# A change to a kernel

A Trainium2 kernel in raw Bass. Each change is traced through the code before it is run; then its result is given, and at the end why.

## The inputs

From the reference program:

~~~python
D_MODEL = 1024
BATCH = 1
SEQ = 512
DEPTH = 1
GRID_W = 64
CTX_LEN = 256
N_HEADS_NA = 8
HEAD_DIM_NA = 64
WIN_H = 8
WIN_W = 16
NA_QCOLS = 16
NA_KCOLS = 32
N_HEADS_MLA = 8
MLA_Q_RANK = 768
MLA_KV_RANK = 256
MLA_NOPE_DIM = 64
MLA_ROPE_DIM = 32
MLA_V_DIM = 64
D_FF = 2816
ROPE_BASE = 10000.0
RMS_EPS = 1e-6
ATTN_QBLOCK = 128
N_MOD = 9
HALF_STEP = 0.5
NA_WIDTH = N_HEADS_NA * HEAD_DIM_NA
MLA_QK_DIM = MLA_NOPE_DIM + MLA_ROPE_DIM
IN_SPLITS = (NA_WIDTH, 2 * NA_WIDTH, 3 * NA_WIDTH, 3 * NA_WIDTH + MLA_Q_RANK,
             3 * NA_WIDTH + MLA_Q_RANK + MLA_KV_RANK,
             3 * NA_WIDTH + MLA_Q_RANK + MLA_KV_RANK + MLA_ROPE_DIM)
IN_COLS = IN_SPLITS[-1] + 2 * D_MODEL
PLE_DIM = 256
ML_HEADS = 4
ML_DQK = 128
ML_DV = 256
ML_CONV = 4
ML_CHUNK = 64
SW_Q_HEADS = 16
SW_KV_HEADS = 4
SW_HEAD_DIM = 64
SW_WINDOW = 128
D_FF_2 = 4 * D_MODEL
EPS = 1e-6
ML_QK_W = ML_HEADS * ML_DQK
ML_V_W = ML_HEADS * ML_DV
SW_Q_W = SW_Q_HEADS * SW_HEAD_DIM
def setup_inputs(seed=0):
    out = dict(first_inputs(seed))
    for name, value in second_inputs(seed + 1).items():
        if name != "x":
            out[name + "_2"] = value
    return out
def setup_inputs(seed=0):
    import zlib
    import numpy as np
    out = dict(_drawn_inputs(seed))
    spreads = {}
    factors = {'norm_g': 4.601,
     'b_gate': 3.954,
     'g_q_lora': 8.0,
     'g_kv_lora': 8.0,
     'rpb': 8.0,
     'mlstm_norm_g_2': 4.099,
     'sinks_2': 36.306,
     'norm_ple_g_2': 35.088}
    for name, (base, spread) in spreads.items():
        noise = np.random.default_rng([zlib.crc32(name.encode()), seed]).standard_normal(out[name].shape)
        drawn = base * np.exp(spread * noise) if base else spread * noise
        out[name] = jnp.asarray(drawn.astype(out[name].dtype))
    for name, factor in factors.items():
        out[name] = (out[name] * factor).astype(out[name].dtype)
    return out
~~~

## The kernel

This version passes the check below. Parts that the changes do not touch are left out, as marked.

~~~python
from contextlib import ExitStack
import numpy as np
import concourse.bass as bass
from concourse import mybir
F32 = mybir.dt.float32
ALU = mybir.AluOpType
ACT = mybir.ActivationFunctionType
AX = mybir.AxisListType
P = 128
D = 1024
KC = D // P
S = 512
CTX = 256
T = S + CTX
# ... lines 15 to 17 left out
GRID_W, GRID_H = 64, 8
N_BLK, Q_COLS, K_COLS, WIN_W = 4, 16, 32, 16
K_START = [min(max(j * Q_COLS - WIN_W // 2, 0), GRID_W - K_COLS) for j in range(N_BLK)]
NA_HEADS, NA_D = 8, 64
ML_Q_RANK, ML_KV_RANK, NOPE, ROPE, V_D = 768, 256, 64, 32, 64
QK_D = NOPE + ROPE
QR, KVR = ML_Q_RANK // P, ML_KV_RANK // P
FF = 2816 // P
FF2 = 4 * D // P
RPB_H, RPB_W = 15, 31
BIAS_W = K_COLS + Q_COLS
X_HEADS, X_DK, X_DV = 4, 128, 256
SW_HEADS, SW_KV, SW_D, SW_W = 16, 4, 64, 128
RING = 4
UNIT = 16 * P
# ... lines 33 to 64 left out
HALF = S // 2
PHASE = 8
UP2 = [SEQ["up2a"] + f if f < 16 else SEQ["up2c"] + f - 16 for f in range(FF)]
# ... lines 68 to 93 stand in the diff
        out[name] = at
        at += n
    return out, at
PARAM, N_PARAM = _places([("b_ada", 2 * N_MOD * KC), ("norm_g", 2 * 6 * KC), ("b_gate", 2 * KC), ("g_q", QR),
# ... lines 98 to 103 left out
NA_S = (0, 1, 6)
SCALE1, SCALE2, SCALE3, GATE1, GATE2, GATE3 = range(6)
OG_IN = ((2,), (3, 4), (5,), (6, 7))
def build(nc, xT, cB, w_ada, params, consts, weights, rpb, pT, out):
    with ExitStack() as ctx:
        def sb(name, n):
            return ctx.enter_context(nc.sbuf_tensor(name, [P, n], F32))
        def sem(name):
            return ctx.enter_context(nc.semaphore(name))
        def view(t, at, a, b):
            return t[:, at:at + a * b].rearrange("p (a b) -> p a b", a=a)
        bank = ctx.enter_context(nc.psum_tensor("banks", [P, 8, 512], F32))
        x_t = sb("residual", KC * T)
        h_t = sb("normed", KC * T)
        big = sb("big", 20736)
        ring = sb("weight_ring", RING * UNIT)
        sq_t = sb("scratch_a", 2 * T)
        tmp_t = sb("scratch_b", 2 * T)
# ... lines 122 to 124 left out
        bias_t = sb("rpb_rows", NA_HEADS * GRID_H * BIAS_W)
# ... lines 126 to 130 left out
        bm_t = sb("bias_mask", 2 * 256)
        p_sb = sb("p_embed", 2 * S)
        X = view(x_t, 0, KC, T)
        H = view(h_t, 0, KC, T)
        SQ = view(sq_t, 0, 2, T)
        TMP = view(tmp_t, 0, 2, T)
# ... lines 137 to 147 left out
        def con(name, i, n, rows=P):
            return cst[0:rows, CONST[name] + i:CONST[name] + i + n]
        ident, ones = con("ident", 0, P), con("ones", 0, P)
        eps = par("eps")
        HID = view(big, 0, FF, T)
        QA = view(big, 0, 4, S)
        KA = view(big, 2048, 4, T)
        VA = view(big, 5120, 4, N_BLK * 256 + CTX)
        CQ = view(big, 10240, QR, S)
        CKV = view(big, 13312, KVR, T)
        KR = big[:, 14848:14848 + T]
        VN = view(big, 15616, 10, 512)
        KM = view(big, 2048, NA_HEADS, T)
        OM = view(big, 8192, 4, S)
        QM = view(big, 15616, NA_HEADS, S)
        VM = view(big, 10240, 6, 512)
# ... lines 164 to 172 stand in the diff
            return [bias_t[:, (5 * s + i) * HALF:(5 * s + i + 1) * HALF] for i in range(5)]
        QK = view(big, 0, 8, S)
        VX = view(big, 4096, 4, 1024)
        QS = view(big, 8192, 8, S)
        KS = view(big, 12288, SW_KV, S)
        VS = view(big, 14336, 4, 256)
        YA = view(big, 15360, 8, S)
# ... lines 180 to 184 left out
        unit_begun = sem("unit_begun")
        inputs_landed, rpb_landed, stored = sem("inputs_landed"), sem("rpb_landed"), sem("output_stored")
        N_LOADS = 4
        dve_c = sem("dve_chain")
        def stages(count, name, *signals):
            shared = {s: sem(f"{name}_{s}") for s in signals}
            return [dict(shared, base=i * KC, turn=i) for i in range(count)]
        def st(name, *signals):
            return stages(1, name, *signals)[0]
        ada = st("ada", "c_landed", "silu", "landed0", "landed1", "landed2", "landed3", "pair_landed0", "pair_landed1", "done", "got")
# ... lines 195 to 205 stand in the diff
        ana = st("att_na", "s", "bias", "biased", "max", "exp", "norm", "t", "tc", "pv", "oc")
        amla = st("att_mla", "s", "max", "exp", "norm", "t", "tc", "pv", "oc")
        asw = st("att_sw", "s", "biased", "max", "exp", "norm", "t", "tc", "pv", "oc")
# ... lines 209 to 214 left out
        gate = st("gates", "pre", "exp", "lf", "soft", "rows", "cols", "ready")
        ml = st("mlstm", "bcast", "minus_m", "diag", "e", "s", "w", "used", "acc", "floor", "num", "sq", "ssq", "root", "head")
        og = st("ogate", "done", "act", "gate", "free")
# ... lines 218 to 223 stand in the diff
            return rows.rearrange("p (r w) -> p r w", w=GRID_W)[:, :, first:first + K_COLS]
        def q_blocks(b):
            dst = QA[:, b, :].rearrange("p (j r c) -> p r j c", j=N_BLK, r=GRID_H)
# ... lines 227 to 232 left out
        def slot(n, at=0, k=UNIT):
            base = (n % RING) * UNIT + at
            return ring[:, base:base + k]
        def zones(v):
            return [bank[:, 3 * (v % 2) + i, 0:HALF] for i in range(3)]
# ... lines 238 to 241 left out
        def _(sp):
# ... lines 243 to 250 left out
            def load_pair(n, part, o, half, at, tiles):
# ... lines 252 to 254 left out
                dst = slot(n, 0, src.shape[0] * tiles * P).rearrange("p (u f) -> p u f", u=src.shape[0])
# ... lines 256 to 281 left out
        def _(pe):
            def begin(n, i=0):
                pe.wait_ge(landed[n % RING], i * 16 + 16 * (n // RING + 1))
            def mm(o, w, r, start, stop, first=False):
                ins = nc.tensor.matmul(o, w, r, start=start, stop=stop)
                if first:
                    ins.then_inc(unit_begun, 1)
                return ins
            def sum_squares(g, k, parts, banks, count=KC):
                pe.wait_ge(g["sq"], g["base"] + k + 1)
                for (a, b, _), n in zip(parts, banks):
                    last = nc.tensor.matmul(bank[:, n, 0:b - a], ones, SQ[:, k % 2, a:b],
                                            start=(k == 0), stop=(k == count - 1))
                return last
# ... lines 296 to 309 left out
            def out_chunks(g, free, n, i, o0, tiles, rhs, parts, per_unit, sums=None, peel=False):
                unit = -1
                for j in range(2):
                    if not (peel):
                        pe.wait_ge(free, o0 + (g["base"] + j - 1))
                    for t in range(tiles):
                        at = j * tiles + t
                        new = at // per_unit != unit
                        unit = at // per_unit
                        if new:
                            begin(n + unit, i)
                        for a, b, c in parts:
# ... lines 322 to 384 stand in the diff
                nc.tensor.matmul(bank[:, 6, :], ones, SQA[:, S:2 * S], start=False, stop=False)
                pe.wait_ge(g["done"], 4 * g["turn"] + 4)
                nc.tensor.matmul(bank[:, 6, :], ones, SQB[:, 0:S], start=False, stop=False)
                nc.tensor.matmul(bank[:, 6, :], ones, SQB[:, S:2 * S], start=False, stop=True).then_inc(g["used"], 1)
            def out_projection(g, free, name, tiles, rhs, parts, per_unit, sums):
                units = 2 * tiles // per_unit
                out_chunks(g, free, SEQ[name], 0, 0, tiles, rhs, parts, per_unit, sums, peel=True)
                if units == RING:
                    rounds(pe, 1, KC // 2, lambda i: out_chunks(g, free, SEQ[name], i, 2 * i, tiles, rhs, parts,
                                                                per_unit, sums))
                else:
# ... lines 396 to 402 stand in the diff
                    if o >= 2:
                        pe.wait_ge(g["free"], g["base"] + o - 1)
                    for q, rows in ((0, branch_a), (1, branch_b)):
# ... lines 406 to 577 left out
                      mla_values, 2, (4, 5), 2, 4)
            pe.wait_ge(amla["oc"], NA_HEADS)
            merged(mrg1, "merge1", 4, QA, OM)
# ... lines 581 to 592 stand in the diff
                n = SEQ["qk_m"] + b // 2
                if b % 2 == 0:
                    begin(n)
                if b >= 4:
                    pe.wait_ge(conv["mixed"], b - 3)
                for k in range(KC):
                    if b == 0:
                        pe.wait_ge(nmix["ready"], k + 1)
# ... lines 601 to 674 left out
            for h in range(X_HEADS):
# ... lines 676 to 701 left out
                for v in range(2):
                    pe.wait_ge(ml["sq"], 2 * h + v + 1)
# ... lines 704 to 706 left out
                    og_chunk(b)
            pe.wait_ge(ml["root"], X_HEADS)
            pe.wait_ge(og["act"], 8)
# ... lines 710 to 723 stand in the diff
                n = SEQ["ple"] + o
                s = o % 2
                begin(n)
                if o >= 2:
                    pe.wait_ge(ple["free"], o - 1)
                for k in range(KC):
                    if o == 0:
                        pe.wait_ge(nple["ready"], nple["base"] + k + 1)
# ... lines 732 to 740 left out
        def _(act):
# ... lines 742 to 754 left out
            def root(g, parts, banks, signal, features):
# ... lines 756 to 779 left out
            def down_out(g, o, j, parts, peeled):
# ... lines 781 to 786 left out
                for a, b, c in parts:
                    dst = H[:, o, a:b] if isinstance(o, int) else \
# ... lines 789 to 791 left out
            def down(g, parts):
# ... lines 793 to 797 left out
            def fast_snap(v):
                s1 = tmps(v % 2)[0]
                act.wait_ge(prod, 7 * v + 1)
# ... lines 801 to 821 stand in the diff
                    if m >= 1:
                        squares(v0, m - 1, rows, g)
                squares(v0, 3, rows, g)
            def squares(v0, m, rows, g):
                act.wait_ge(took, 5 * (v0 + m + 1))
# ... lines 827 to 872 left out
            def proj_out(b):
# ... lines 874 to 881 left out
                dst = KR[0:m, :] if b == 20 else (KA if b < 8 else CKV)[:, b % 4 if b < 12 else b - 18, :]
# ... lines 883 to 917 left out
            for h in range(NA_HEADS):
                act.wait_ge(gen["k"], h + 1)
                A(KM[0:NOPE, h, 0:S], bank[0:NOPE, 2 * (h % 2), :], ACT.Copy)
                A(KM[0:NOPE, h, S:T], bank[0:NOPE, 2 * (h % 2) + 1, 0:CTX], ACT.Copy).then_inc(gen["kc"], 1)
# ... lines 922 to 927 left out
            act.wait_ge(amla["pv"], NA_HEADS * 4)
            merge_gates(mrg1, True)
            act.wait_ge(mrg1["free"], KC)
# ... lines 931 to 945 stand in the diff
            norm(nmix, LAT, None)
            for b in range(8):
                act.wait_ge(conv["mixed"], b + 1)
                A(QK[:, b, :], TMP5[:, b % 2, :], ACT.Silu).then_inc(conv["ready"], 1)
            for b in range(0, 20, 2):
                act.wait_ge(prj2["done"], b + 1)
                if b < 8:
                    A(VX[:, 0:2, (b // 2) * 256:(b // 2 + 1) * 256],
                      bank[:, b % 4, :].rearrange("p (t n) -> p t n", t=2), ACT.Copy).then_inc(prj2["act"], 1)
# ... lines 955 to 1012 left out
                A(OG[b], OG[b], ACT.Sigmoid).then_inc(og["gate"], 1)
            act.wait_ge(ml["head"], X_HEADS)
            merge_gates(mrg2, False)
# ... lines 1016 to 1032 stand in the diff
                if o < KC:
                    act.wait_ge(ple["done"], o + 1)
                    if o >= 2:
                        act.wait_ge(nfin["xnew"], nfin["base"] + o - 1)
                    A(TMP5[:, o % 2, :], bank[:, 2 * (o % 2), :], ACT.Sigmoid).then_inc(ple["gate"], 1)
                if o >= 1:
                    k = o - 1
                    act.wait_ge(nfin["xnew"], nfin["base"] + k + 1)
                    if k >= 2:
                        act.wait_ge(nfin["sq_used"], nfin["base"] + k - 1)
# ... lines 1043 to 1045 left out
        def _(dve):
            V = nc.vector
            chain = [0]
# ... lines 1049 to 1052 left out
            def mark(ins):
                chain[0] += 1
                ins.then_inc(dve_c, 1)
                return chain[0]
            def norm(g, parts, scale, shifted):
                dve.wait_ge(g["root"], g["turn"] + len(parts))
                width = parts[-1][1]
# ... lines 1060 to 1064 left out
            def post_norm(g, parts, gate_row):
                dve.wait_ge(g["y_root"], len(parts))
                width = parts[-1][1]
# ... lines 1068 to 1100 left out
            def ada_add(m, n, acc):
                if isinstance(m, int):
                    dst, bias = mods_t[:, m:m + n], par("b_ada", m, n)
                else:
                    dst, bias = mods_t[:, bass.ds(m, n)], prm[:, bass.ds(m + PARAM["b_ada"], n)]
# ... lines 1106 to 1113 left out
            def product(g, f, j, parts):
                def hid(a, b):
                    return HID[:, f, a:b] if isinstance(f, int) else \
                        HID[:, bass.ds(f, 1), a:b].rearrange("p o t -> p (o t)")
                n = len(parts)
                dve.wait_ge(g["act"], n * f + 1)
                if n == 2:
                    V.tensor_tensor(hid(0, S), TMP[:, j, 0:S], bank[:, 3 * j + 1, :], ALU.mult)
                    dve.wait_ge(g["act"], n * f + 2)
                    V.tensor_tensor(hid(S, T), TMP[:, j, S:T], bank[:, 3 * j + 2, CTX:2 * CTX],
# ... lines 1124 to 1143 stand in the diff
                dve.wait_ge(dve_c, chain[0])
                dve.wait_ge(prod, 7 * v + 2)
                dve.wait_ge(snap, v + 1)
                V.tensor_tensor(u2, zb, s1, ALU.add).then_inc(took, 1)
                dve.wait_ge(prod, 7 * v + 4)
                V.tensor_tensor(u3, zb, s1, ALU.add).then_inc(took, 1)
                dve.wait_ge(took, 5 * v + 2)
                V.tensor_tensor(last22, zc, u3, ALU.add).then_inc(took, 1)
                dve.wait_ge(took, 5 * v + 3)
            def fast_c21(v, dst):
                dve.wait_ge(prod, 7 * v + 6)
                V.tensor_tensor(dst, zones(v)[1], tmps(v % 2)[0], ALU.add).then_inc(took, 1)
# ... lines 1156 to 1161 stand in the diff
                if f >= 2:
                    dve.wait_ge(hid, f - 1)
                fast_heads(v, x22)
                fast_c21(v, u3)
                dve.wait_ge(took, 5 * v + 4)
# ... lines 1167 to 1175 stand in the diff
                dve.wait_ge(took, 5 * v + 5)
# ... lines 1177 to 1182 stand in the diff
                fast_c12(v, Y2[:, o, :])
            def down_add(v, o, old1, old2, new1, new2):
                _, u2, u3, x22, _ = tmps(v % 2)
                fast_heads(v, x22)
                link(V.tensor_tensor(u2, u2, old2[:, o, :], ALU.add))
                mark(V.tensor_tensor(new2[:, o + 1, :], x22, old2[:, o + 1, :], ALU.add))
                dve.wait_ge(prod, 7 * v + 5)
                mark(V.tensor_tensor(new1[:, o, :], zones(v)[0], old1[:, o, :], ALU.add))
                fast_c21(v, u3)
                dve.wait_ge(took, 5 * v + 4)
                mark(V.tensor_tensor(new1[:, o + 1, :], u3, old1[:, o + 1, :], ALU.add))
                fast_c12(v, new2[:, o, :])
# ... lines 1195 to 1202 stand in the diff
                def body(i):
                    for j in range(2):
                        residual_add(g, done, 2 * i + j, j)
                rounds(dve, 0, KC // 2, body)
            def merge(g, dst):
                for o in range(KC):
                    s = o % 2
                    dve.wait_ge(g["gate"], 2 * (g["base"] + o) + 1)
                    mark(V.tensor_tensor(SQ5[:, s, :], SQ5[:, s, :], bank[:, 4 * s + 2, :], ALU.mult))
                    dve.wait_ge(g["gate"], 2 * (g["base"] + o) + 2)
# ... lines 1213 to 1255 left out
            dve.wait_ge(ada["got"], 1 + KC + 28)
            mark(gate_coef(GATE1, 2, 0.5, 1))
            mark(scale_coef(SCALE2, 4, 2))
# ... lines 1259 to 1264 stand in the diff
            for b in range(1, 21, 2):
                dve.wait_ge(proj["done"], b + 1)
                s = b % 3
                if b < 4:
                    dst, src = q_blocks(b)
                    V.tensor_scalar(dst, src, NA_D ** -0.5, None, ALU.mult).then_inc(proj["dve"], 1)
                elif 8 <= b < 12:
                    for dst, src in v_blocks(b):
                        ins = V.tensor_copy(dst, src)
                    ins.then_inc(proj["dve"], 1)
                elif 12 <= b < 18:
                    V.tensor_copy(CQ[:, b - 12, :], bank[:, 2 * s, :]).then_inc(proj["dve"], 1)
                else:
                    dst = (KA if b < 8 else CKV)[:, b % 4 if b < 12 else b - 18, :]
# ... lines 1279 to 1283 left out
            def na_maxima(u):
                dve.wait_ge(ana["bias"], u + 1)
                ins = V.tensor_tensor(bank[:, NA_S[u % 3], 0:256], bank[:, NA_S[u % 3], 0:256],
# ... lines 1287 to 1297 left out
            def na_take(h):
                e = NA_D * (h % 2)
                dst = QA[e:e + NA_D, h // 2, :].rearrange("p (r j c) -> p j r c", r=GRID_H, j=N_BLK)
# ... lines 1301 to 1333 left out
            def mla_maxima(u):
                s = u % 2
                V.tensor_reduce(stat_col(u, 0), bank[:, 2 * s:2 * s + 2, :].rearrange("p a b -> p (a b)")[:, 0:T],
                                AX.X, ALU.max, negate=True).then_inc(amla["max"], 1)
            def mla_take(h):
                e = V_D * (h % 2)
# ... lines 1340 to 1370 stand in the diff
            norm(nmix, LAT, plain("mix_g"), False)
            for b in range(8):
                dve.wait_ge(conv["raw"], b + 1)
                if b >= 2:
                    dve.wait_ge(conv["ready"], b - 1)
                acc = TMP5[:, b % 2, :]
                link(V.tensor_scalar(acc, bank[:, b % 4, :], par("conv", 4 * b + 3), None, ALU.mult))
                for back in range(1, 4):
                    ins = V.scalar_tensor_tensor(acc[:, back:S], bank[:, b % 4, 0:S - back],
# ... lines 1380 to 1383 left out
            for b in range(1, 20, 2):
# ... lines 1385 to 1391 left out
                elif b == 17:
                    for q in range(4):
                        ins = V.tensor_copy(KS[64 * (q // 2):64 * (q // 2) + 64, 2 + q % 2, :],
# ... lines 1395 to 1405 left out
            def sw_maxima(u):
                s, pair, lo = u % 2, u // 4, (P if u % 4 == 0 else 0)
                rows = bank[:, 2 * s:2 * s + 2, lo:256]
# ... lines 1409 to 1436 left out
            V.tensor_tensor(ROWS[0:4, 4, :], ROWS[0:4, 3, :], ROWS[0:4, 5, :], ALU.add).then_inc(gate["rows"], 1)
            dve.wait_ge(gate["cols"], 1)
            V.tensor_copy(ACOL, bank[:, 7, 0:16].rearrange("p (c h) -> p c h", c=4)).then_inc(gate["ready"], 1)
            for h in range(X_HEADS):
# ... lines 1441 to 1466 left out
                for v in range(2):
                    ins = V.scalar_tensor_tensor(YA[:, 2 * h + v, :], YA[:, 2 * h + v, :], par("mlstm_g", 2 * h + v),
# ... lines 1469 to 1471 left out
                ins.then_inc(ml["head"], 1)
            for b in range(8):
                dve.wait_ge(og["gate"], b + 1)
                if b == 0:
                    dve.wait_ge(ml["head"], X_HEADS)
                V.tensor_tensor(YA[:, b, :], YA[:, b, :], OG[b], ALU.mult).then_inc(og["free"], 1)
            merge(mrg2, MR2)
# ... lines 1479 to 1511 stand in the diff
            for o in range(KC):
                s = o % 2
                dve.wait_ge(ple["gate"], o + 1)
                V.tensor_tensor(TMP5[:, s, :], TMP5[:, s, :], bank[:, 2 * s + 1, :], ALU.mult).then_inc(ple["free"], 1)
                dve.wait_ge(ple["free"], o + 1)
                V.tensor_tensor(X[:, o, 0:S], X[:, o, 0:S], TMP5[:, s, :], ALU.add).then_inc(nfin["xnew"], 1)
            norm(nfin, LAT, plain("final_g"), False)
        @block.gpsimd
        def _(pool):
            for k in range(0, 2 * KC, 4):
                at = (k + KC) % (2 * KC)
# ... lines 1523 to 1537 left out
            for u in range(NA_HEADS * N_BLK):
# ... lines 1539 to 1541 left out
                at = K_START[j] - Q_COLS * j + Q_COLS
                nc.gpsimd.tensor_tensor(bm_t[:, 256 * (u % 2):256 * (u % 2) + 256].rearrange("p (a k) -> p a k", a=8),
                                        BIAS[:, h, :, at:at + K_COLS], con("na_mask", j * K_COLS, K_COLS).unsqueeze(1)
# ... lines 1545 to 1552 stand in the diff
                    pool.wait_ge(prod, 7 * (v - 1))
                T(w[2], a11, a21, ALU.subtract).then_inc(sums_c, 1)
                T(w[0], a21, a22, ALU.add)
                pool.wait_ge(sums_c, 2 * v + 1)
                T(w[1], a22, w[2], ALU.subtract).then_inc(sums_c, 1)
                pool.wait_ge(sums_c, 2 * v + 2)
                T(w[3], a12, w[1], ALU.subtract).then_inc(sums, 1)
# ... lines 1560 to 1572 left out
def _weights(i):
    out = np.zeros((N_UNITS, P, UNIT), np.float32)
    def put(name, units):
        units = units.reshape(units.shape[0], P, -1)
# ... lines 1577 to 1581 left out
    def down(w):
# ... lines 1583 to 1647 left out
        at = NOPE + axis * 2 * half
# ... lines 1649 to 1699 left out
~~~

## The check

Each version is built for the chip and then run in the instruction-level simulator with its race detector on. The run must end, and the outputs must be finite and agree with the reference within bounds. A version can fail by a data race, a semaphore race, a deadlock, NaN or inf, wrong values, a read of memory that it has not written, or a refusal by the build. The simulator fills memory that was never written with NaN and refuses most reads of bytes that still belong to an earlier tile. The race detector takes semaphore waits and drains, with what follows from them, as order. Queue order serves between TensorE's matmuls and transposes, except in the row-tile case below; on another engine it does not order a compute instruction's write after an earlier compute instruction's read, whatever the distance. It also counts as data races, when nothing orders them, two engines on one PSUM bank and 32-partition quadrant, reads included; two matmuls from different row tiles of one tiling mode into one bank and quadrant; and two Pool instructions in which different Q7 cores both read or both write the same 16 partitions, the cores being counted from each operand's start partition. A wait on an engine's compute instruction covers its earlier compute instructions. Most reads of SBUF or PSUM bytes last written under another tensor's name are refused, padding included.

## Change 1, to the kernel above

~~~diff
--- before.py
+++ after.py
@@ -68,26 +68,32 @@
 UP3 = [SEQ["up3a"] + j if j < 8 else SEQ["up3b"] + j - 8 if j < 12 else SEQ["up3c"] + j - 12 for j in range(16)]
 DOWN2 = [SEQ["down2a"], SEQ["down2b"], SEQ["down2c"]]
 DOWN3 = [SEQ["down3a"], SEQ["down3b"], SEQ["down3c"], SEQ["down3d"]]
-FFN2 = [("up", 0, 8), ("up", 8, 16), ("down", 0, 4), ("up", 16, 22), ("down", 1, 4), ("down", 2, 3)]
-FFN3 = [("up", 0, 4), ("up", 4, 8), ("down", 0, 4), ("up", 8, 12), ("down", 1, 4), ("up", 12, 16), ("down", 2, 4),
-        ("down", 3, 4)]
-V_FFN2, V_FFN3 = 0, FF + 12
-V_UP2 = [0, 8, 20]
-V_DOWN2 = [16, 26, 30]
-V_UP3 = [34, 38, 46, 54]
-V_DOWN3 = [42, 50, 58, 62]
-V_END = 66
+FAST = []
+def _fast(n, kp, copied):
+    FAST.append((n, kp, copied))
+    return len(FAST) - 1
+def _ups(units, a, b):
+    return {f: _fast(units[f], 4, True) for f in range(a, b)}
+def _downs(units, i, kp, copied):
+    return [_fast(units[i] + m, kp, copied) for m in range(4)]
+V_UP2 = _ups(UP2, 1, 16)
+V_DOWN2 = [_downs(DOWN2, 0, 4, True)]
+V_UP2.update(_ups(UP2, 16, FF))
+V_DOWN2 += [_downs(DOWN2, 1, 4, False), _downs(DOWN2, 2, 3, False)]
+V_FFN3 = len(FAST)
+V_UP3 = _ups(UP3, 1, 8)
+V_DOWN3 = [_downs(DOWN3, 0, 4, False)]
+V_UP3.update(_ups(UP3, 8, 12))
+V_DOWN3.append(_downs(DOWN3, 1, 4, False))
+V_UP3.update(_ups(UP3, 12, 16))
+V_DOWN3 += [_downs(DOWN3, 2, 4, False), _downs(DOWN3, 3, 4, False)]
+V_END = len(FAST)
+TOTALS_2 = [6 + 4 * n for n in (0, 4, 8, 11)]
+TOTALS_3 = [TOTALS_2[-1] + 6 + 4 * n for n in (0, 4, 8, 12, 16)]
 def unit_of(v):
-    for name, starts, units, per in (("UP2", V_UP2, UP2, 8), ("UP3", V_UP3, UP3, 4)):
-        for i, at in enumerate(starts):
-            if at <= v < at + per and per * i + v - at < len(units):
-                return units[per * i + v - at], 4
-    for starts, units in ((V_DOWN2, DOWN2), (V_DOWN3, DOWN3)):
-        for i, at in enumerate(starts):
-            if at <= v < at + 4:
-                return units[i] + v - at, 3 if (units is DOWN2 and i == 2) else 4
+    return FAST[v][0:2]
 def copied_upto(v):
-    return sum(1 for u in range(v + 1) if not any(at <= u < at + 4 for at in V_DOWN2[1:] + V_DOWN3))
+    return sum(1 for u in range(v + 1) if FAST[u][2])
 def _places(columns):
     at, out = 0, {}
     for name, n in columns:
@@ -164,9 +170,22 @@
         PM = view(big, 13312, 3, T)
         MR1 = view(big, 2048, KC, S)
         HR = [view(big, 0, PHASE, S), view(big, 4096, PHASE, S)]
-        HT = view(big, 8192, 4, 4 * HALF)
-        TH = view(big, 12288, 4, 4 * HALF)
+        HT = [view(big, 8192, 3, 4 * HALF), view(big, 11264, 2, 4 * HALF)]
+        TH = view(big, 13312, 3, 4 * HALF)
         SUMS = [big[:, 16384:18432], big[:, 18432:20480]]
+        def row_sum(buffer, rows, i, p, n=1):
+            if buffer < 2 and i == 0:
+                return rows[:, 2 * p:2 * (p + n):2, HALF:S]
+            if buffer == 2 and i == 0:
+                t, at = (bias_t, 10 * HALF) if p < 2 else (bm_t, 0)
+            elif buffer == 1 and i == 3:
+                t, at = (sq_t, 2 * S) if p < 2 else (tmp_t, 2 * S)
+            else:
+                t, at = None, 0
+            if t is not None:
+                return t[:, at + p % 2 * HALF:at + (p % 2 + n) * HALF].rearrange("p (k t) -> p k t", k=n)
+            block = (HT + [TH])[buffer][:, i - 1, :]
+            return block[:, p * HALF:(p + n) * HALF].rearrange("p (k t) -> p k t", k=n)
         Y1, Y2 = H[:, :, S:S + HALF], X[:, :, S:S + HALF]
         SQA, SQB = sq_t[:, 0:2 * S], tmp_t[:, 0:2 * S]
         def tmps(s):
@@ -195,11 +214,11 @@
         p_landed = sem("p_landed")
         up1 = st("up1", "done", "act", "free")
         down1, out1 = stages(2, "sublayer", "done", "free", "sq", "sq_used")
-        out2 = st("add", "done")
+        out2 = dict(st("add", "done"), base=KC)
         n0 = st("norm_0", "sq", "sq_used", "root", "scaled", "ready")
         na, nb = (st(f"norm_{n}", "y_root", "xnew", "sq", "sq_used", "root", "scaled", "ready") for n in ("a", "b"))
-        nmix = st("norm_mix", "y_root", "xnew", "sq", "sq_used", "root", "ready")
-        nmlp, nfin = stages(2, "norm_late", "xnew", "sq", "sq_used", "root", "ready")
+        nmix, nmlp, nfin = stages(3, "norm_late", "xnew", "sq", "sq_used", "root", "ready")
+        nmix["y_root"] = sem("norm_mix_y_root")
         nple = st("norm_ple", "root", "ready")
         proj = st("proj", "done", "act", "dve")
         vt = st("vt", "done", "act", "dve")
@@ -218,6 +237,7 @@
         sums, sums_c, prod = sem("weight_sums"), sem("weight_sums_chain"), sem("fast_products")
         snap, c11, took = sem("first_copied"), sem("c11_taken"), sem("products_taken")
         silued, hid, hts = sem("second_gate"), sem("hidden_done"), sem("row_sums")
+        first_done, first_act = sem("first_unit_done"), sem("first_unit_act")
         sq2, sq3 = stages(2, "squares", "done", "added", "used")
         block = ctx.enter_context(nc.Block())
         def grid_cols(rows, first):
@@ -322,63 +342,67 @@
                             last = mm(bank[:, 2 * j + c, 0:b - a], slot(n + unit, (at % per_unit) * P, P),
                                       rhs[:, t, a:b], t == 0, t == tiles - 1, new and c == 0)
                     last.then_inc(g["done"], 1)
-                    if sums and not (peel and j == 0):
+                    if sums and sums[0] is not g and not (peel and j == 0):
                         sg, banks = sums
                         pe.wait_ge(sg["sq"], o0 + (sg["base"] + j))
                         for (a, b, _), q in zip(parts, banks):
                             last = nc.tensor.matmul(bank[:, q, 0:b - a], ones, SQ[:, 1 - j, a:b],
                                                     start=(peel and j == 1), stop=False)
                         last.then_inc(sg["sq_used"], 1)
-            def fast(v, rows, t, rows_sem=None, rows_at=0, t_at=None):
+            def fast(v, rows, buffer, totals=None, freed=None):
                 n, kp = unit_of(v)
                 za, zb, zc = zones(v)
-                a = [slot(n, i * kp * P, kp * P) for i in range(4)]
                 w = [SUMS[v % 2][:, i * kp * P:(i + 1) * kp * P] for i in range(4)]
-                def product(z, stationary, moving, opens):
+                def raw(m, j):
+                    return lambda p: slot(n, (m * 2 * kp + 2 * p + j) * P, P)
+                def total(i):
+                    return lambda p: w[i][:, p * P:(p + 1) * P]
+                def rows_raw(j, l):
+                    return lambda p: rows[:, 2 * p + j, l * HALF:(l + 1) * HALF]
+                def rows_total(i):
+                    return lambda p: row_sum(buffer, rows, i, p)[:, 0, :]
+                def product(z, stationary, moving, opens, begins=False):
                     for p in range(kp):
-                        last = nc.tensor.matmul(z, stationary[:, p * P:(p + 1) * P], moving[:, p, :],
+                        last = nc.tensor.matmul(z, stationary(p), moving(p),
                                                 start=opens and p == 0, stop=p == kp - 1, skip_group_check=True)
+                        if begins and p == 0:
+                            last.then_inc(unit_begun, 1)
                     return last.then_inc(prod, 1)
-                def raw(j, l):
-                    return rows[:, j * kp:(j + 1) * kp, l * HALF:(l + 1) * HALF]
-                def total(i):
-                    return t[:, i, 0:kp * HALF].rearrange("p (k t) -> p k t", k=kp)
                 begin(n)
                 if v >= 2:
                     pe.wait_ge(c11, copied_upto(v - 2))
                     pe.wait_ge(took, 5 * (v - 1))
-                for p in range(kp):
-                    if rows_sem is not None:
-                        pe.wait_ge(rows_sem, rows_at + p)
-                    last = mm(za, a[0][:, p * P:(p + 1) * P], raw(0, 0)[:, p, :], p == 0, p == kp - 1, p == 0)
-                last.then_inc(prod, 1)
+                if freed is not None:
+                    pe.wait_ge(hid, freed)
+                product(za, raw(0, 0), rows_raw(0, 0), True, True)
                 pe.wait_ge(sums, v + 1)
-                if t_at is not None:
-                    pe.wait_ge(hts, t_at + 2)
-                product(zb, w[1], total(1), True)
-                product(zc, w[0], total(0), True)
-                if t_at is not None:
-                    pe.wait_ge(hts, t_at + 3)
+                if totals is not None:
+                    pe.wait_ge(hts, totals)
+                product(zb, total(1), rows_total(1), True)
+                product(zc, total(0), rows_total(0), True)
                 pe.wait_ge(took, 5 * v + 1)
-                product(zb, w[2], total(2), False)
+                product(zb, total(2), rows_total(2), False)
                 pe.wait_ge(snap, v + 1)
-                product(za, a[1], raw(1, 0), False)
-                if t_at is not None:
-                    pe.wait_ge(hts, t_at + 4)
+                product(za, raw(0, 1), rows_raw(1, 0), False)
                 pe.wait_ge(took, 5 * v + 2)
-                product(zb, a[3], total(3), False)
+                product(zb, raw(1, 1), rows_total(3), False)
                 pe.wait_ge(took, 5 * v + 3)
-                product(zc, w[3], raw(1, 1), False)
-            def fast_up(vs, normed=None, t_at=None):
+                product(zc, total(3), rows_raw(1, 1), False)
+            def first_up(n, s, g):
+                begin(n)
+                for k in range(KC):
+                    pe.wait_ge(g["ready"], g["base"] + k + 1)
+                    for w in range(2):
+                        last = mm(bank[:, 3 * s + w, :], slot(n, (w * KC + k) * P, P), H[:, k, 0:S], k == 0,
+                                  k == KC - 1, k == 0 and w == 0)
+                last.then_inc(first_done, 1)
+            def fast_up(vs, hidden=None, totals=None):
+                for i, v in enumerate(vs):
+                    fast(v, H, 2, totals if i == 0 else None, hidden if i == 1 else None)
+            def fast_down(vs, i, hidden, totals):
+                pe.wait_ge(hid, hidden)
                 for v in vs:
-                    if normed is not None and v == vs[0]:
-                        fast(v, H, TH, normed["ready"], normed["base"] + 1, t_at)
-                    else:
-                        fast(v, H, TH)
-            def fast_down(v0, i, t, hidden, t_at):
-                pe.wait_ge(hid, hidden)
-                for v in range(v0, v0 + 4):
-                    fast(v, HR[i % 2], t, t_at=t_at if v == v0 else None)
+                    fast(v, HR[i % 2], i % 2, totals)
             def squares_total(g):
                 pe.wait_ge(g["added"], 2 * g["turn"] + 2)
                 nc.tensor.matmul(bank[:, 6, :], ones, SQA[:, 0:S], start=True, stop=False)
@@ -396,7 +420,16 @@
                     for i in range(1, KC // 2):
                         out_chunks(g, free, SEQ[name] + units * i, 0, 2 * i, tiles, rhs, parts, per_unit, sums)
                 sg, banks = sums
-                sum_squares(sg, KC - 1, parts, banks).then_inc(sg["sq_used"], 1)
+                if sg is g:
+                    pe.wait_ge(sg["sq_used"], sg["base"] + KC - 1)
+                    for (a, b, _), q in zip(parts, banks):
+                        nc.tensor.matmul(bank[:, q, 0:b - a], ones, TMP[:, 0, a:b], start=True, stop=False)
+                    pe.wait_ge(sg["sq"], sg["base"] + KC)
+                    for (a, b, _), q in zip(parts, banks):
+                        last = nc.tensor.matmul(bank[:, q, 0:b - a], ones, SQ[:, 1, a:b], start=False, stop=True)
+                    last.then_inc(sg["sq_used"], 1)
+                else:
+                    sum_squares(sg, KC - 1, parts, banks).then_inc(sg["sq_used"], 1)
             def merged(g, name, per_branch, branch_a, branch_b, rows_ready=None):
                 for o in range(KC):
                     s = o % 2
@@ -581,12 +614,12 @@
             pe.wait_ge(mrg1["free"], KC)
             out_projection(out1, out1["free"], "out1", KC, MR1, LAT, 16, (out1, (4, 5)))
             norm_sums(nb, LAT)
-            fast_up(range(0, 8), nb, 0)
-            fast_up(range(8, 16))
-            fast_down(16, 0, HT, 8, 4)
-            fast_up(range(20, 26))
-            fast_down(26, 1, HT, 16, 8)
-            fast_down(30, 2, TH, 22, 12)
+            first_up(UP2[0], (V_UP2[1] + 1) % 2, nb)
+            fast_up([V_UP2[f] for f in range(1, 16)], 1, TOTALS_2[0])
+            fast_down(V_DOWN2[0], 0, 8, TOTALS_2[1])
+            fast_up([V_UP2[f] for f in range(16, FF)])
+            fast_down(V_DOWN2[1], 1, 16, TOTALS_2[2])
+            fast_down(V_DOWN2[2], 2, 22, TOTALS_2[3])
             squares_total(sq2)
             norm_sums(nmix, LAT)
             for b in range(8):
@@ -710,14 +743,14 @@
             merged(mrg2, "merge2", 8, YA, QS, og["free"])
             pe.wait_ge(mrg2["free"], 2 * KC)
             out_projection(out2, nmlp["xnew"], "out2", KC, MR2, LAT, 16, (nmlp, (6,)))
-            fast_up(range(34, 38), nmlp, 16)
-            fast_up(range(38, 42))
-            fast_down(42, 0, HT, 26, 20)
-            fast_up(range(46, 50))
-            fast_down(50, 1, HT, 30, 24)
-            fast_up(range(54, 58))
-            fast_down(58, 2, HT, 34, 28)
-            fast_down(62, 3, TH, 38, 32)
+            first_up(UP3[0], (V_UP3[1] + 1) % 2, nmlp)
+            fast_up([V_UP3[j] for j in range(1, 8)], FF + 1, TOTALS_3[0])
+            fast_down(V_DOWN3[0], 0, FF + 4, TOTALS_3[1])
+            fast_up([V_UP3[j] for j in range(8, 12)])
+            fast_down(V_DOWN3[1], 1, FF + 8, TOTALS_3[2])
+            fast_up([V_UP3[j] for j in range(12, 16)])
+            fast_down(V_DOWN3[2], 2, FF + 12, TOTALS_3[3])
+            fast_down(V_DOWN3[3], 3, FF + 16, TOTALS_3[4])
             squares_total(sq3)
             pe.wait_ge(p_landed, 16)
             for o in range(KC):
@@ -801,21 +834,31 @@
                 if v >= 2:
                     act.wait_ge(took, 5 * (v - 1))
                 A(s1, zones(v)[0], ACT.Copy).then_inc(snap, 1)
+            def first_up2(s):
+                act.wait_ge(first_done, 1)
+                A(bias_t[:, 5 * s * HALF:(5 * s + 2) * HALF], bank[:, 3 * s, :], ACT.Silu).then_inc(first_act, 1)
+            def first_up3(s):
+                act.wait_ge(first_done, 2)
+                for w in range(2):
+                    A(HR[0][:, w, :], bank[:, 3 * s + w, :], ACT.Relu).then_inc(first_act, 1)
             def up2_units(vs):
                 for v in vs:
                     u2, g1 = tmps(v % 2)[1], tmps(v % 2)[4]
+                    if v == V_UP2[1] + 1:
+                        act.wait_ge(hid, 1)
                     fast_snap(v)
                     act.wait_ge(prod, 7 * v + 5)
                     A(g1, zones(v)[0], ACT.Silu).then_inc(c11, 1)
                     act.wait_ge(took, 5 * (v + 1))
                     A(u2, u2, ACT.Silu).then_inc(silued, 1)
-            def up3_units(v0, i):
+            def up3_units(js, i):
                 if i >= 2:
-                    act.wait_ge(prod, 7 * (V_DOWN3[i - 2] + 4))
-                for j in range(4):
-                    fast_snap(v0 + j)
-                    act.wait_ge(prod, 7 * (v0 + j) + 5)
-                    A(HR[i % 2][:, 2 * j, 0:HALF], zones(v0 + j)[0], ACT.Copy).then_inc(c11, 1)
+                    act.wait_ge(prod, 7 * (V_DOWN3[i - 2][3] + 1))
+                for j in js:
+                    v = V_UP3[j]
+                    fast_snap(v)
+                    act.wait_ge(prod, 7 * v + 5)
+                    A(HR[i % 2][:, 2 * (j % 4), 0:HALF], zones(v)[0], ACT.Copy).then_inc(c11, 1)
             def last_down(v0, rows, g):
                 for m in range(4):
                     fast_snap(v0 + m)
@@ -931,15 +974,16 @@
             down(out1, LAT)
             post_norm(nb, out1, LAT)
             norm(nb, LAT, 6)
-            up2_units(range(0, 16))
-            for v in range(16, 20):
+            first_up2((V_UP2[1] + 1) % 2)
+            up2_units([V_UP2[f] for f in range(1, 16)])
+            for m, v in enumerate(V_DOWN2[0]):
                 fast_snap(v)
                 act.wait_ge(prod, 7 * v + 5)
-                A(Y1[:, 2 * (v - 16), :], zones(v)[0], ACT.Copy).then_inc(c11, 1)
-            up2_units(range(20, 26))
-            for v in range(26, 30):
+                A(Y1[:, 2 * m, :], zones(v)[0], ACT.Copy).then_inc(c11, 1)
+            up2_units([V_UP2[f] for f in range(16, FF)])
+            for v in V_DOWN2[1]:
                 fast_snap(v)
-            last_down(30, H, sq2)
+            last_down(V_DOWN2[2][0], H, sq2)
             act.wait_ge(sq2["used"], 1)
             root(nmix, LAT, (6,), nmix["y_root"], D)
             norm_squares(nmix, S, 1)
@@ -1016,17 +1060,18 @@
             act.wait_ge(mrg2["free"], 2 * KC)
             norm_squares(nmlp, S, 1)
             norm(nmlp, LAT, None)
-            up3_units(34, 0)
-            up3_units(38, 1)
-            for v in range(42, 46):
+            first_up3((V_UP3[1] + 1) % 2)
+            up3_units(range(1, 4), 0)
+            up3_units(range(4, 8), 1)
+            for v in V_DOWN3[0]:
                 fast_snap(v)
-            up3_units(46, 2)
-            for v in range(50, 54):
+            up3_units(range(8, 12), 2)
+            for v in V_DOWN3[1]:
                 fast_snap(v)
-            up3_units(54, 3)
-            for v in range(58, 62):
+            up3_units(range(12, 16), 3)
+            for v in V_DOWN3[2]:
                 fast_snap(v)
-            last_down(62, X, sq3)
+            last_down(V_DOWN3[3][0], X, sq3)
             act.wait_ge(sq3["used"], 2)
             root(nple, LAT, (6,), nple["root"], D)
             for o in range(KC + 1):
@@ -1124,20 +1169,31 @@
                                     ALU.mult).then_inc(g["free"], 1)
                 else:
                     V.tensor_tensor(hid(0, S), TMP[:, j, 0:S], bank[:, 3 * j + 1, :], ALU.mult).then_inc(g["free"], 1)
-            def row_sums(dst, rows, kp):
-                def raw(j, l):
-                    return rows[:, j * kp:(j + 1) * kp, l * HALF:(l + 1) * HALF]
+            row_sums_done = [0]
+            def row_sums_of(buffer, rows, groups):
+                def raw(j, l, p, n):
+                    return rows[:, 2 * p + j:2 * (p + n):2, l * HALF:(l + 1) * HALF]
+                def each(i, a, b):
+                    for p, n in groups(i):
+                        V.tensor_tensor(row_sum(buffer, rows, i, p, n), a(p, n), b(p, n),
+                                        ALU.subtract).then_inc(hts, 1)
+                        row_sums_done[0] += 1
+                    return row_sums_done[0]
                 def total(i):
-                    return dst[:, i, 0:kp * HALF].rearrange("p (k t) -> p k t", k=kp)
-                at = row_sums_done[0]
-                V.tensor_tensor(total(0), raw(0, 1), raw(0, 0), ALU.subtract).then_inc(hts, 1)
-                dve.wait_ge(hts, at + 1)
-                V.tensor_tensor(total(1), raw(1, 1), total(0), ALU.subtract).then_inc(hts, 1)
-                V.tensor_tensor(total(2), raw(1, 1), raw(0, 1), ALU.subtract).then_inc(hts, 1)
-                dve.wait_ge(hts, at + 2)
-                V.tensor_tensor(total(3), raw(1, 0), total(1), ALU.subtract).then_inc(hts, 1)
-                row_sums_done[0] += 4
-            row_sums_done = [0]
+                    return lambda p, n: row_sum(buffer, rows, i, p, n)
+                at = each(2, lambda p, n: raw(1, 1, p, n), lambda p, n: raw(0, 1, p, n))
+                if buffer < 2:
+                    dve.wait_ge(hts, at)
+                at = each(0, lambda p, n: raw(0, 1, p, n), lambda p, n: raw(0, 0, p, n))
+                dve.wait_ge(hts, at)
+                at = each(1, lambda p, n: raw(1, 1, p, n), total(0))
+                dve.wait_ge(hts, at)
+                each(3, lambda p, n: raw(1, 0, p, n), total(1))
+            def pair_sums(i, p):
+                dve.wait_ge(dve_c, chain[0])
+                row_sums_of(i % 2, HR[i % 2], lambda i: [(p, 1)])
+            def all_sums():
+                row_sums_of(2, H, lambda i: [(0, 4)] if i > 1 else [(0, 2), (2, 2)])
             def fast_heads(v, last22):
                 s1, u2, u3, _, _ = tmps(v % 2)
                 _, zb, zc = zones(v)
@@ -1156,6 +1212,21 @@
             def fast_c12(v, dst):
                 dve.wait_ge(prod, 7 * v + 7)
                 return V.tensor_tensor(dst, zones(v)[2], tmps(v % 2)[1], ALU.add).then_inc(took, 1)
+            def first_up2(s):
+                dst = HR[0][:, 0, :]
+                dve.wait_ge(first_act, 1)
+                V.tensor_tensor(dst, bias_t[:, 5 * s * HALF:(5 * s + 2) * HALF], bank[:, 3 * s + 1, :],
+                                ALU.mult).then_inc(hid, 1)
+            def first_up3(s):
+                for w in range(2):
+                    dst = HR[0][:, w, :]
+                    dve.wait_ge(first_act, 2 + w)
+                    ins = V.tensor_tensor(dst, dst, bank[:, 3 * s + w, :], ALU.mult)
+                    if w == 0:
+                        mark(ins)
+                ins.then_inc(hid, 1)
+                dve.wait_ge(hid, FF + 1)
+                pair_sums(0, 0)
             def up2_unit(v, f):
                 _, u2, u3, x22, g1 = tmps(v % 2)
                 dst = HR[f // PHASE % 2][:, f % PHASE, :]
@@ -1167,9 +1238,13 @@
                 dve.wait_ge(c11, copied_upto(v))
                 mark(V.tensor_tensor(dst[:, 0:HALF], u3, g1, ALU.mult))
                 fast_c12(v, u2)
-                dve.wait_ge(silued, f + 1)
+                dve.wait_ge(silued, f)
                 V.tensor_tensor(dst[:, HALF:S], x22, u2, ALU.mult).then_inc(hid, 1)
-            def up3_unit(v, hr, t):
+                if f % 2 == 1:
+                    dve.wait_ge(hid, f + 1)
+                    pair_sums(f // PHASE, f % PHASE // 2)
+            def up3_unit(v, j):
+                hr, t = HR[j // 4 % 2], 2 * (j % 4)
                 fast_heads(v, hr[:, t + 1, HALF:S])
                 fast_c21(v, hr[:, t + 1, 0:HALF])
                 fast_c12(v, hr[:, t, HALF:S])
@@ -1177,6 +1252,8 @@
                 dve.wait_ge(c11, copied_upto(v))
                 rows = hr[:, t:t + 2, :]
                 V.scalar_tensor_tensor(rows, rows, 0.0, rows, ALU.max, ALU.mult).then_inc(hid, 1)
+                dve.wait_ge(hid, FF + j + 1)
+                pair_sums(j // 4, j % 4)
             def down2_first(v, o):
                 fast_heads(v, Y2[:, o + 1, :])
                 fast_c21(v, Y1[:, o + 1, :])
@@ -1195,8 +1272,17 @@
             def add_squares(g, m):
                 dve.wait_ge(g["done"], 4 * g["turn"] + m + 1)
                 V.tensor_tensor(SQA, SQA, SQB, ALU.add).then_inc(g["added"], 1)
+            def squares_added(g, width):
+                at = g["base"]
+                dve.wait_ge(g["sq"], at + 1)
+                V.tensor_copy(TMP[:, 0, 0:width], SQ[:, 0, 0:width]).then_inc(g["sq_used"], 1)
+                for o in range(1, KC - 1):
+                    dve.wait_ge(g["sq"], at + o + 1)
+                    dve.wait_ge(g["sq_used"], at + o)
+                    V.tensor_tensor(TMP[:, 0, 0:width], TMP[:, 0, 0:width], SQ[:, o % 2, 0:width],
+                                    ALU.add).then_inc(g["sq_used"], 1)
             def residual_add(g, done, o, j):
-                dve.wait_ge(done, o + (g["base"] + 1))
+                dve.wait_ge(done, o + 1)
                 x = X[:, o, 0:S] if isinstance(o, int) else X[:, bass.ds(o, 1), 0:S].rearrange("p o t -> p (o t)")
                 V.tensor_tensor(x, x, bank[:, 2 * j, :], ALU.add).then_inc(g["xnew"], 1)
             def residual_adds(g, done):
@@ -1259,6 +1345,7 @@
             mark(gate_coef(GATE2, 5, 1.0, 3))
             mark(scale_coef(SCALE3, 7, 4))
             link(gate_coef(GATE3, 8, 0.5, 5))
+            squares_added(down1, T)
             dve.wait_ge(down1["free"], KC)
             post_norm(na, BOTH, GATE1)
             norm(na, BOTH, modulated(SCALE2), True)
@@ -1340,31 +1427,23 @@
                 return V.tensor_copy(OM[e:e + V_D, h // 2, :], bank[e:e + V_D, 6 + h % 2, :])
             attention(amla, NA_HEADS * 4, mla_maxima, plain_normalise(amla, PM, T), 4, mla_take)
             merge(mrg1, MR1)
+            squares_added(out1, S)
             dve.wait_ge(out1["free"], 2 * KC)
             post_norm(nb, LAT, GATE2)
             norm(nb, LAT, modulated(SCALE3), True)
             dve.wait_ge(nb["ready"], KC)
-            row_sums(TH, H, 4)
-            for f in range(8):
-                up2_unit(f, f)
-            dve.wait_ge(hid, 8)
-            row_sums(HT, HR[0], 4)
-            for f in range(8, 16):
-                up2_unit(f, f)
-            for m in range(4):
-                down2_first(16 + m, 2 * m)
-            dve.wait_ge(prod, 7 * 20)
-            dve.wait_ge(hid, 16)
-            row_sums(HT, HR[1], 4)
-            for f in range(16, 22):
-                up2_unit(f + 4, f)
-            dve.wait_ge(prod, 7 * 26)
-            dve.wait_ge(hid, 22)
-            row_sums(TH, HR[0], 3)
-            for m in range(4):
-                down_add(26 + m, 2 * m, Y1, Y2, Y1, Y2)
-            for m in range(4):
-                down_add(30 + m, 2 * m, Y1, Y2, H[:, :, 0:HALF], H[:, :, HALF:S])
+            all_sums()
+            first_up2((V_UP2[1] + 1) % 2)
+            for f in range(1, 16):
+                up2_unit(V_UP2[f], f)
+            for m, v in enumerate(V_DOWN2[0]):
+                down2_first(v, 2 * m)
+            for f in range(16, FF):
+                up2_unit(V_UP2[f], f)
+            for m, v in enumerate(V_DOWN2[1]):
+                down_add(v, 2 * m, Y1, Y2, Y1, Y2)
+            for m, v in enumerate(V_DOWN2[2]):
+                down_add(v, 2 * m, Y1, Y2, H[:, :, 0:HALF], H[:, :, HALF:S])
                 if m >= 2:
                     add_squares(sq2, m - 1)
             post_norm(nmix, LAT, GATE3)
@@ -1479,33 +1558,17 @@
             residual_adds(nmlp, out2["done"])
             norm(nmlp, LAT, plain("mlp_g"), False)
             XA, XB = X[:, :, 0:HALF], X[:, :, HALF:S]
-            dve.wait_ge(nmlp["ready"], KC)
-            row_sums(TH, H, 4)
-            for j in range(4):
-                up3_unit(34 + j, HR[0], 2 * j)
-            dve.wait_ge(hid, 26)
-            row_sums(HT, HR[0], 4)
-            for j in range(4):
-                up3_unit(38 + j, HR[1], 2 * j)
-            for m in range(4):
-                down_add(42 + m, 2 * m, XA, XB, XA, XB)
-            dve.wait_ge(hid, 30)
-            row_sums(HT, HR[1], 4)
-            for j in range(4):
-                up3_unit(46 + j, HR[0], 2 * j)
-            for m in range(4):
-                down_add(50 + m, 2 * m, XA, XB, XA, XB)
-            dve.wait_ge(hid, 34)
-            row_sums(HT, HR[0], 4)
-            for j in range(4):
-                up3_unit(54 + j, HR[1], 2 * j)
-            dve.wait_ge(prod, 7 * 58)
-            dve.wait_ge(hid, 38)
-            row_sums(TH, HR[1], 4)
-            for m in range(4):
-                down_add(58 + m, 2 * m, XA, XB, XA, XB)
-            for m in range(4):
-                down_add(62 + m, 2 * m, XA, XB, XA, XB)
+            dve.wait_ge(nmlp["ready"], nmlp["base"] + KC)
+            all_sums()
+            first_up3((V_UP3[1] + 1) % 2)
+            for i in range(4):
+                for j in range(max(4 * i, 1), 4 * i + 4):
+                    up3_unit(V_UP3[j], j)
+                if i >= 1:
+                    for m, v in enumerate(V_DOWN3[i - 1]):
+                        down_add(v, 2 * m, XA, XB, XA, XB)
+            for m, v in enumerate(V_DOWN3[3]):
+                down_add(v, 2 * m, XA, XB, XA, XB)
                 if m >= 2:
                     add_squares(sq3, m - 1)
             norm(nple, LAT, plain("ple_g"), False)
@@ -1545,8 +1608,9 @@
                                         .to_broadcast([P, GRID_H, K_COLS]), ALU.add).then_inc(ana["bias"], 1)
             def weight_sums(v):
                 n, kp = unit_of(v)
-                a11, a12, a21, a22 = (slot(n, i * kp * P, kp * P) for i in range(4))
-                w = [SUMS[v % 2][:, i * kp * P:(i + 1) * kp * P] for i in range(4)]
+                a11, a12, a21, a22 = (slot(n, m * 2 * kp * P, 2 * kp * P).rearrange("p (k j c) -> p k j c", j=2, c=P)[:, :, j, :]
+                                      for m in range(2) for j in range(2))
+                w = [SUMS[v % 2][:, i * kp * P:(i + 1) * kp * P].rearrange("p (k c) -> p k c", c=P) for i in range(4)]
                 T = nc.gpsimd.tensor_tensor
                 pool.wait_ge(landed[n % RING], 16 * (n // RING + 1))
                 if v >= 2:
~~~

### Trace

**Step 1. Hunks in order.**
- Unit tables: FAST, V_UP2, V_DOWN2, V_UP3, V_DOWN3, TOTALS_2, TOTALS_3. V_FFN2 and FFN2/FFN3 go.
- Row sums: HT becomes two buffers, TH has 3 blocks; `row_sum` also uses bias_t, bm_t, sq_t and tmp_t.
- Semaphores: `out2` base KC; nmix joins nmlp and nfin; `first_done`, `first_act` are new.
- PE: own-sublayer sums leave `out_chunks`; `fast` pairs rows 2p, 2p+1; `first_up`; call lists.
- ACT: `first_up2`, `first_up3`, `up3_units`, call lists.
- DVE: `row_sums_of`, `pair_sums`, `all_sums`, first units, `squares_added`, `residual_add`, call lists.
- Pool: the `weight_sums` views.

**Step 2. Numbering.** up2 f=1..15 is v 0..14; down 15..18; f=16..21 is 19..24; downs 25..28 and 29..32. V_FFN3=33; up3 j=1..7 is 33..39; down 40..43; 44..47; 48..51; 52..55; 56..59; 60..63; V_END=64. PE, ACT and DVE all walk this order. `copied` is true for ups and the first up2 down, which are exactly the ACT groups that increment c11. `last_down(V_DOWN2[2][0], ...)` uses v0+m, and the four are consecutive. The Pool loop bounds are left out.

**Step 3. Does the host layout still fit?** Old tile: block 2m+j, tile p, offset (m·2kp + j·kp + p)·P. New: `slot(n, (m * 2 * kp + 2 * p + j) * P, P)`. Inside one m both number k-tiles 0..2kp-1; only the split into halves becomes even/odd. Rows follow with `rows[:, 2 * p + j, ...]`, and the Pool with `"p (k j c) -> p k j c"`. So `_weights` need not change. `first_up` reads (w·KC+k)·P, and 2kp=8=KC. The seven products keep their order za, zb, zc, zb, za, zb, zc, so the 7v+i waits hold.

**Step 4. Sizes of the new sums.** HT is 8192..11264 and 11264..13312, TH 13312..16384, SUMS from 16384. bias_t has 8·8·48=3072 columns; 10·256+512=3072, and `tmps` ends at 2560. bm_t has 512, used 0..512. sq_t and tmp_t have 1536; 1024..1536 is used, beyond SQA/SQB. Indices: buffer 1, i=3, p=2 gives tmp_t 1024..1280; p=3 gives 1280..1536. All within bounds.

**Step 5. hts counts.** `all_sums` increments 1 (i=2), 2 (i=0), 2 (i=1), 1 (i=3): 6. Each pair adds 4. After 4, 8 and 11 pairs: 22, 38, 50, as TOTALS_2. The third network starts at 50: 56, 72, 88, 104, 120, as TOTALS_3. f=21 makes pair 2 of phase 2, so kp=3 is complete.

**Step 6. Does total 0 destroy a needed row?** For buffers 0 and 1 it overwrites raw(0,1). total 2 reads raw(0,1) first and `dve.wait_ge(hts, at)` stands between. The PE uses raw(0,0), raw(1,0), raw(1,1) and the totals, never raw(0,1). The early za product before the hts wait reads only columns 0:HALF. RAW between totals 0, 1 and 3 is closed by the two later waits. No loss.

**Step 7. pair_sums inputs.** At f=1: row 0 comes from `first_up2` (hid 1), row 1 gives hid 2; the code waits `hid, f + 1` and dve_c. up3 j waits FF+j+1; j=0 waits 23. silued counts from f=1, so `silued, f` is exact. Fresh rows are covered.

**Step 8. First units and banks.** s=(0+1)%2=1: banks 3, 4 while v=0 takes 0..2. v=1 takes 3..5 after `hid` 1. In the third network s=(33+1)%2=0: banks 0, 1; v=33 takes 3..5 and v=34 waits hid 23. ACT reads bank 3 and then DVE reads bank 4 after first_act 1. In the other, DVE reads bank 0 after 2 and bank 1 after 3. The hid increment sits on the last DVE reader. The Trainium skill's collision rule is by bank and quadrant, and no two engines meet in one.

**Step 9. Scratch of first_up2.** ACT writes bias_t 1280..1792, `tmps(1)` slots 0 and 1. v=1 also snaps there: `if v == V_UP2[1] + 1: act.wait_ge(hid, 1)`. DVE writes u2 of v=1 only after snap 2, which follows that wait, so its own earlier read is ordered too. The next reuse, f=2, waits hid 1.

**Step 10. Buffer reuse.** Phase 2 rewrites HR[0] and HT[0] after DVE waited 7v+7 for the first down group; ACT waits prod 7·(43+1)=308 before its copy. Phase 3 rewrites HT[1] and the sq_t/tmp_t tails after DVE finished v 48..51. SQ[:,1] columns 768..1280 overlap the tail, but the earlier norm's PE reads precede `ready`, and the later squares follow the final downs. TH, bias_t and bm_t stay intact across up groups.

**Step 11. squares_added.** Can two incrementers of sq_used confuse a wait? DVE adds 7: the copy, then o=1..6. PE waits base+7 and adds the eighth. The next sublayer's first DVE increment needs sq 9, after ACT's root on the first. ACT rewrites SQ[o%2] after o-1, which is the DVE read of o-2. PE adds TMP[:,0] with start, then SQ[:,1] after sq base+8, stop. Width T for down1 and S for out1 match the parts. TMP's last product reads precede the down matmuls. A DVE wait before it, `ada["got"]`, could close a cycle only if the work it waits for came after down1; those lines are left out, so this is not shown either way. For out1 the preceding `merge` finishes before the projection.

**Step 12. Shared norm_late.** Bases 0, 8, 16. out2 with base 8 waits xnew 2+8-1=9, the first nmlp residual. `done` is its own counter, now `o + 1`. The nmlp sums wait sq 10 for o=1. The ready wait became base+KC, and root uses turn. y_root for nmix is separate and waited at 1. Any literal in left-out lines cannot be tested.

**Step 13. Progress and operands.** PE first unit → ACT first_act → DVE hid → v=1. v=0 needs hts 6, which DVE gives before first_up2, so nothing turns back. unit_begun fires once per unit at p=0; kp≥3 keeps it off the prod instruction. The new DVE products take one PSUM input each; the Pool touches SBUF only. Stepped slices such as 1:8:2 have four rows in numpy style, equal on both inputs.

**Step 14. Weighing.** No fault follows from the printed lines. The riskiest access is total 0 written over live hidden rows; it is closed by the wait after total 2 and by the products never reading raw(0,1). What remains open lies in left-out lines: the Pool loop bounds, the ada order and literals on shared semaphores. The forecast is a pass.

Verdict before the run: it passes the check (chance of passing: 76 in 100).

### Result

The version passed the check. It also gave the right result on a Trainium2 chip.

## Why change 1 passed

A near version failed with a data race:

~~~text
RaceCondition: Single-core race (core 0)
READ(normed) without proper synchronization with prior op WRITE(normed) which is DVE instruction #1597, but this READ is only synchronized with DVE instructions through #1595.
[cut]
~~~

From that version to this one:

~~~diff
--- before.py
+++ after.py
@@ -1559,4 +1559,5 @@
             norm(nmlp, LAT, plain("mlp_g"), False)
             XA, XB = X[:, :, 0:HALF], X[:, :, HALF:S]
+            dve.wait_ge(nmlp["ready"], nmlp["base"] + KC)
             all_sums()
             first_up3((V_UP3[1] + 1) % 2)
~~~

The weakest place is the first read of the normalised rows by the new row sums. `norm(nmlp, LAT, plain("mlp_g"), False)` runs on VectorE, and `all_sums()`, on the same queue, subtracts slices of `H`, the view of the tensor named `normed`. The Trainium skill says VectorE's drain does not make a same-engine read after a write safe, and that a semaphore removes the hazard. The line that gives it is `dve.wait_ge(nmlp["ready"], nmlp["base"] + KC)`.

The base matters. `stages(3, "norm_late", ...)` makes nmix, nmlp and nfin share `ready`, with bases 0, 8 and 16, so the wait is for 16. The kernel before the change waited for `KC`, which was right while nmlp had base 0. With the shared counter, 8 would be met by nmix's increments already (not run).

The near version differs by this one line. Its message says a read of `normed` was synchronized with DVE only through #1595, while the write was #1597. The reader is likely one of the `all_sums` subtractions and the writer one of the row writes of `norm`. `first_up` on the PE waits for each row itself, but that orders nothing for VectorE's read.

The trace in hindsight. The forecast was right. Step 12 touched the deciding line in one clause, "The ready wait became base+KC", without saying which read it guards. Step 7's "Fresh rows are covered" treats `pair_sums` only, and step 14 named the total 0 overwrite as the riskiest access, so the place where the near version broke was not examined.

Recounted and right: 64 fast units of seven products each, hts 6, 22, 38, 50 and 56 to 120, prod 308, banks 3, 4 and 0, 1. Step 12's "sq 10 for o=1" holds for square 1; output chunk 1 waits for 9.

Step 11's rewrite rule for SQ and the order of the `ada["got"]` work, and step 2's Pool bounds, rested on left-out lines; the pass settles in the simulator that they cause no fault.

To carry over. When a norm stage joins a shared semaphore and new VectorE operations read the rows VectorE has just normalised, check that a wait stands between the last write and the first read, and that its count includes the stage's new base.
